# A change to a kernel

A Trainium2 kernel in raw Bass. Each change is traced through the code before it is run; then its result is given, and at the end why.

## The inputs

From the reference program:

~~~python
D_MODEL = 1024
BATCH = 1
SEQ = 128
DEPTH = 1
DEC_BATCH = 1
DEC_SEQ = 512
PAST_LEN = 128
GRID_W = 64
D_CONV = D_MODEL // 2
CONV_GROUPS = 8
CONV_WIDTH = 3
GLA_HEADS = 4
GLA_DV = (D_MODEL - D_CONV) // GLA_HEADS
GLA_DK = GLA_DV // 2
GLA_DK_TOT = GLA_HEADS * GLA_DK
GLA_DV_TOT = GLA_HEADS * GLA_DV
GLA_LOW_RANK = 16
GLA_TAU = 16.0
GLA_CHUNK = 64
N_EXPERTS = 16
EC_CAPACITY_FACTOR = 2
D_EXPERT = 1024
N_MOD = 6
EPS = 1e-6
SPLIT_SIZES = (D_CONV, D_CONV, D_CONV, GLA_DK_TOT, GLA_DK_TOT, GLA_DV_TOT, GLA_DV_TOT, 2 * GLA_LOW_RANK)
P_TOT = 3 * D_CONV + 2 * GLA_DK_TOT + 2 * GLA_DV_TOT + 2 * GLA_LOW_RANK
kernel_name = "hybrid_conv_gla_ec_moe_diffusion_step"
_drawn_inputs = setup_inputs
def setup_inputs(seed: int = 0) -> dict:
    key = jax.random.key(seed)
    ks = jax.random.split(key, 24)
    nrm = lambda k, shape, s: jax.random.normal(k, shape, jnp.float32) * s
    D = D_MODEL
    return {
        "x_prompt": nrm(ks[0], (BATCH, SEQ, D), 1.0),
        "x_sample": nrm(ks[1], (DEC_BATCH, DEC_SEQ, D), 1.0),
        "state_gla_fwd": nrm(ks[2], (DEC_BATCH, DEPTH, GLA_HEADS, GLA_DK, GLA_DV), 0.5),
        "state_gla_bwd": nrm(ks[3], (DEC_BATCH, DEPTH, GLA_HEADS, GLA_DK, GLA_DV), 0.5),
        "c": nrm(ks[4], (DEC_BATCH, D), 1.0),
        "c_ctx": nrm(ks[5], (D,), 1.0),
        "w_mod": nrm(ks[6], (DEPTH, D, N_MOD * D), 0.5 * D ** -0.5),
        "b_mod": nrm(ks[7], (DEPTH, N_MOD * D), 0.02),
        "g_norm1": 1.0 + nrm(ks[8], (DEPTH, D), 0.02),
        "g_norm2": 1.0 + nrm(ks[9], (DEPTH, D), 0.02),
        "w_in": nrm(ks[10], (DEPTH, D, P_TOT), D ** -0.5),
        "w_conv": nrm(ks[11], (DEPTH, CONV_WIDTH, D_CONV), CONV_WIDTH ** -0.5),
        "b_conv": nrm(ks[12], (DEPTH, D_CONV), 0.02),
        "w_a_up_f": nrm(ks[13], (DEPTH, GLA_LOW_RANK, GLA_DK_TOT), GLA_LOW_RANK ** -0.5),
        "b_a_f": 1.0 + nrm(ks[14], (DEPTH, GLA_DK_TOT), 0.5),
        "w_a_up_b": nrm(ks[15], (DEPTH, GLA_LOW_RANK, GLA_DK_TOT), GLA_LOW_RANK ** -0.5),
        "b_a_b": 1.0 + nrm(ks[16], (DEPTH, GLA_DK_TOT), 0.5),
        "g_gla_norm": 1.0 + nrm(ks[17], (DEPTH, GLA_HEADS, GLA_DV), 0.02),
        "w_out": nrm(ks[18], (DEPTH, D, D), D ** -0.5),
        "w_router": nrm(ks[19], (DEPTH, D, N_EXPERTS), D ** -0.5),
        "w_gate": nrm(ks[20], (DEPTH, N_EXPERTS, D, D_EXPERT), D ** -0.5),
        "w_up": nrm(ks[21], (DEPTH, N_EXPERTS, D, D_EXPERT), D ** -0.5),
        "w_down": nrm(ks[22], (DEPTH, N_EXPERTS, D_EXPERT, D), D_EXPERT ** -0.5),
        "g_final": 1.0 + nrm(ks[23], (D,), 0.02),
    }
def setup_inputs(seed=0):
    import zlib
    import numpy as np
    out = dict(_drawn_inputs(seed))
    spreads = {}
    factors = {'state_gla_fwd': 8.0,
     'state_gla_bwd': 8.0,
     'g_norm2': 7.779,
     'b_conv': 8.0,
     'g_gla_norm': 8.0,
     'g_final': 2.898}
    for name, (base, spread) in spreads.items():
        noise = np.random.default_rng([zlib.crc32(name.encode()), seed]).standard_normal(out[name].shape)
        drawn = base * np.exp(spread * noise) if base else spread * noise
        out[name] = __import__('jax').numpy.asarray(drawn.astype(out[name].dtype))
    for name, factor in factors.items():
        out[name] = (out[name] * factor).astype(out[name].dtype)
    return out
~~~

## The kernel

This version passes the check below. Parts that the changes do not touch are left out, as marked.

~~~python
from contextlib import ExitStack
import concourse.bass as bass
from concourse import mybir
F32 = mybir.dt.float32
F32R = mybir.dt.float32r
U32 = mybir.dt.uint32
I32 = mybir.dt.int32
ALU = mybir.AluOpType
ACT = mybir.ActivationFunctionType
AX = mybir.AxisListType
P = 128
D = 1024
KC = D // P
T_LAT, T_CTX = 512, 128
T = T_LAT + T_CTX
NT = T // P
HALF = T // 2
GRID_W = 64
CH = D // 2 // P
H, DK, DV = 4, 64, 128
# ... lines 21 to 24 left out
E = 16
CAP_L, CAP_C = 2 * T_LAT // E, 2 * T_CTX // E
SLOTS = CAP_L + CAP_C
# ... lines 28 to 34 left out
TURNS = RING_SLOTS + 2
RING_PLACES = (1, 2, 3, 7, 5, 0, 6, 4, 8, 9)
BY_ROWS = RING_PLACES.index(8)
SLOT = 4 * D * 4
RING = 229368 // 32 * 32 - RING_SLOTS * SLOT
A_X = WORK
# ... lines 41 to 55 left out
W_YT = A_P2
W_KS = W_YT + 10240
W_HI = W_YT + 20480
W_XR = W_HI + 16384
B_XS = A_P2
B_XT = B_XS + 8192
# ... lines 62 to 77 left out
def first_phase_jobs():
    jobs = ["prm", "xT0", "mod0a", "xT1", "mod2a", "xT2", "modT0a", "xT3", "modT2a", "xT4", "mod0b", "mod2b"]
    jobs += ["modT0b", "modT2b", "mod1a", "mod3a", "modT1a", "modT3a", "mod1b", "mod3b", "modT1b", "modT3b", "q0", "q1", "k0", "alow", "k1", "la0"]
    jobs += ["v0", "v1", "la1", "mod4", "v2", "mod9", "v3", "v4", "mod5", "prm2", "ks0", "ks1", "modT4", "modT9", "la2"]
    jobs += ["xc0", "xc1", "modT5", "xc2", "mod10", "xc3", "ks2", "modT10"]
    jobs += ["xv0", "la3", "xv1", "mod6", "xv2", "modT6", "xv3", "mod11", "ks3"]
# ... lines 84 to 103 stand in the diff
    at = CLAIMS.index
    def ended(pair):
        name = last[pair]
        return (-1, pair) if name is None else (at(HELD.get(name, name)), at(name) if name not in HELD else len(CLAIMS) + at(name))
    for name in CLAIMS:
        free = [p for p in range(4) if ended(p)[0] < at(name)]
        pair = FORCED[name] if name in FORCED else min(free, key=ended)
        PAIR[name], BEFORE[name] = pair, last[pair]
# ... lines 112 to 118 stand in the diff
         "mod7", "xb", "mod8", "wo0", "wo1"]
PLACES = [2, 5, 0, 1, 4, 1, 6, 0, 6, 0, 1, 6, 6, 0, 6, 1, 1, 0, 0, 1]
IN_COLS = {"xb": 0, "xc": 512, "xv": 1024, "qk": 1536, "v": 2048, "og": 2560}
CHUNK_UNITS = ["qk", "v", "xc", "xv", "og", "xb"]
QK_PARTS = {f"qk{q}": slice(2 * q, 2 * q + 2) for q in range(4)}
# ... lines 124 to 141 left out
def job(name):
    return JOBS.index(name)
def build(nc, x_prompt, x_sample, s_fwd, s_bwd, c, c_ctx, w_mod, b_mod, g_norm1, g_norm2, w_in, w_conv, b_conv,
# ... lines 145 to 147 left out
    with ctx:
        def at(name, offset, shape, dt=F32):
            return nc.alloc_sbuf_tensor_at(name, shape, dt, offset=offset)
        def sem(name):
            return ctx.enter_context(nc.semaphore(name))
# ... lines 153 to 161 left out
        x_sb = at("x_sb", A_X, [P, NT, D])
        ident = small("ident", [P, P])
# ... lines 164 to 170 left out
        rms = small("rms", [P, 6, NT])
        half_col = small("half_col", [P, 1])
        first_ctx = small("first_ctx", [CAP_C, 1], U32)
# ... lines 174 to 176 left out
        gather_idx = small("gather_idx", [P, E], U32)
        row_l = small("row_l", [P, E], U32)
        row_c = small("row_c", [P, E], U32)
        left_row_c = small("left_row_c", [P, 1], U32)
        gain = small("gain", [P, 2, E])
# ... lines 182 to 213 left out
        gate1b = at("gate1b", RING + 4 * SLOT + 8192, [P, 2, D])
        a_lowT = at("a_lowT", R_ALOW, [P, T])
        xr = at("xr", W_XR, [P, 2, D])
# ... lines 217 to 234 left out
        xT = at("xT", B_XT, [P, 2, KC, 96])
# ... lines 236 to 244 left out
        gate_l = at("gate_l", B_G2L, [P, 512])
        gate_c = at("gate_c", B_G2C, [P, 256])
        gfin_l = at("gfin_l", B_GFL, [P, 512])
        gfin_c = at("gfin_c", B_GFC, [P, 256])
# ... lines 249 to 255 stand in the diff
        topv_l = at("topv_l", RTK + 3072, [48, P])
        topv_c = at("topv_c", RTK + 3584, [E, P])
        topi_l = at("topi_l", RTK + 4096, [48, P], U32)
        topi_c = at("topi_c", RTK + 4608, [E, P], U32)
        selr = at("selr", RTK + 5120, [E, 5, P])
        pad_rows = at("pad_rows", RTK + 7680, [E, P])
        w_scaled = at("w_scaled", A_G2B + 4096, [P, KC, 2, 32])
        group_sum = at("group_sum", A_G2B + 6144, [P, E])
        parts = at("parts", A_G2B + 6656, [P, 2, P])
# ... lines 265 to 269 left out
        pairs = [ctx.enter_context(nc.psum_tensor(f"pair{i}", [P, 2 * 512], F32)) for i in range(4)]
# ... lines 271 to 292 left out
        x_in = [sem(f"x_in{t}") for t in range(NT)]
# ... lines 294 to 302 left out
        hn_out = [sem(f"hn_out{i}") for i in range(2)]
        read_by = {"prm": [(param_ready, 1)], "prm2": [(param_ready, 2)], "alow": [(alow_ready, 1)], "pT": [(probsT_ready, 1)]}
# ... lines 305 to 307 left out
        for t in range(NT):
# ... lines 309 to 311 left out
            read_by[f"o{t}"] = [(o_sq, t + 1), (o_norm, t + 1)]
            read_by[f"oT{t}"] = [(yb_ready, t + 1)]
# ... lines 314 to 326 stand in the diff
            read_by[f"la{h}"] = [(abs_ready, h + 1), (min_ready, h + 1)]
            read_by[f"ks{h}"] = [(ksT_ready, h + 1)]
# ... lines 329 to 342 left out
        def tile(t):
            return slice(t * P, (t + 1) * P)
        def tokens_raw(k):
            return raw[k // (KC // 2)][:, k % (KC // 2), :]
        def claim(pe, name):
            if BEFORE[name]:
                for signal, value in read_by[BEFORE[name]]:
                    pe.wait_ge(signal, value)
            return pairs[PAIR[name]]
        def claim_last(pe, pair):
            for signal, value in read_by[LAST_ON[pair]]:
                pe.wait_ge(signal, value)
        def result(eng, name):
            eng.wait_ge(job_done, job(name) + 1)
            return pairs[PAIR[name]]
# ... lines 358 to 377 left out
        def _(sp):
# ... lines 379 to 437 left out
            def load_rows(n):
                e, u = divmod(n, 6)
                half = u // 2 if u < 4 else u - 4
                w = (w_gate, w_up)[u % 2] if u < 4 else w_down
                src = w[0, e, half * 512:(half + 1) * 512, :]
                sp.dma_start(ring[n % TURNS].rearrange("p k n -> p (k n)"), src.rearrange("(p k) n -> p (k n)", p=P)
                             ).then_inc(w_full[n % TURNS], 16)
# ... lines 445 to 463 left out
            sp.wait_ge(wo_half, NT)
            load_rows(4)
# ... lines 466 to 474 stand in the diff
            sp.wait_ge(job_done, job("lg4") + 1)
# ... lines 476 to 496 left out
        def _(pool):
            g = nc.gpsimd
            steps = [0]
            def link(ins):
                steps[0] += 1
                ins.then_inc(pool_chain, 1)
                pool.wait_ge(pool_chain, steps[0])
# ... lines 504 to 517 left out
            link(g.affine_select(out=keep_f[:, :], in_=keep_f[:, :], compare_op=ALU.is_ge, fill=0.0, base=-1,
                                 pattern=[[1, P]], channel_multiplier=-1))
# ... lines 520 to 522 left out
            link(g.affine_select(out=keep_b[:, :], in_=keep_b[:, :], compare_op=ALU.is_ge, fill=0.0, base=-1,
                                 pattern=[[-1, P]], channel_multiplier=1))
            g.memset(keep_b[C:P, 0:C], 0.0).then_inc(mask_ready, 1)
            pool.wait_ge(mask_ready, 4)
            pool.wait_ge(job_done, job("la3") + 1)
# ... lines 528 to 533 stand in the diff
            g.memset(selr[:, 3:5, :], 0.0).then_inc(pad_ready, 1)
# ... lines 535 to 546 stand in the diff
            g.indirect_dma_start(xs[0:CAP_L, 0, :], None, hn[0:T_LAT, :],
                                 bass.IndirectOffsetOnAxis(ap=gather_idx[0:CAP_L, 0:1], axis=0)).then_inc(xs_full[0], 16)
            c = slice(NT - 1, NT)
            pool.wait_ge(ss_ready, 2 * NT)
            link(g.tensor_scalar(rms[:, 1, c], rms[:, 0, c], EPS, None, ALU.add))
# ... lines 552 to 558 stand in the diff
            def gather(e):
# ... lines 560 to 567 left out
            def add_rows(e):
# ... lines 569 to 571 left out
                    pool.wait_ge(y_added, 16 * e)
# ... lines 573 to 580 stand in the diff
            for e in range(E - 1):
# ... lines 582 to 585 left out
            g.indirect_dma_start(left_l[:, :], None, rows_l,
                                 bass.IndirectOffsetOnAxis(ap=row_l[:, E - 1:E], axis=0)).then_inc(left_in, 16)
            g.indirect_dma_start(left_c[:, :], None, rows_c,
                                 bass.IndirectOffsetOnAxis(ap=left_row_c[:, 0:1], axis=0)).then_inc(left_in, 16)
# ... lines 590 to 604 left out
        def _(act):
            a = nc.scalar
            steps = [0]
            def link(ins):
                steps[0] += 1
                ins.then_inc(act_chain, 1)
                act.wait_ge(act_chain, steps[0])
# ... lines 612 to 633 left out
            def square_sum(t):
                a.activation(xr[:, t % 2, :], x_sb[:, t, :], ACT.Square, scale=D ** -0.5, accum_out=rms[:, 0, t:t + 1]
                             ).then_inc(ss_ready, 1)
# ... lines 637 to 847 left out
            def mixed_hi(t):
                act.wait_ge(yb_ready, t + 1)
                act.wait_ge(ya_ready, CH)
                act.wait_ge(job_done, job("att4" if t < 2 else f"wo{t - 2}") + 1)
                a.activation(yT_hi[:, t % 2, :, :], yT[:, :, tile(t)], ACT.Copy).then_inc(yThi_ready, 1)
# ... lines 853 to 858 left out
            split_hi("wo0", 2)
            o_square(2)
# ... lines 861 to 868 stand in the diff
                split_hi("wo1", j)
            def second_norm(t):
# ... lines 871 to 873 left out
                a.activation(rms[:, 2, t:t + 1], rms[:, 0, t:t + 1], ACT.Sqrt, bias=eps_col[:, 0:1]).then_inc(root_ready, 1)
            def store_rows(t):
                act.wait_ge(xr_ready, NT + t + 1)
                act.dma_start(hn[tile(t), :], xr[:, t % 2, :]).then_inc(hn_out[t % 2], 16)
                act.dma_start(sum_l[tile(t), :], x_sb[:, t, :]).then_inc(sums_out[t], 16)
            def h2_turn(t, half=0):
                pp = result(act, f"x2T{t}")
                if t >= 2:
                    act.wait_ge(job_done, job(f"lg{t - 2}") + 1)
                rows = slice(KC // 2 * half, KC // 2 * half + KC // 2)
                a.activation(h2T[t % 2][:, rows, :], pp[:, 512 * half:512 * half + 512].rearrange("p (k n) -> p k n", n=P),
                             ACT.Copy).then_inc((h2_low, h2_high)[half], 1)
            def router_parts(t):
                act.wait_ge(job_done, job(f"lp{t}") + 1)
                if t >= 2:
                    act.wait_ge(job_done, job(f"lg{t - 2}") + 1)
                a.activation(parts[:, t % 2, :], pairs[PAIR[f"lg{t}"]][:, 0:P], ACT.Copy).then_inc(part_ready, 1)
            for t in range(NT - 1):
# ... lines 892 to 899 left out
                if t < NT - 2:
                    store_rows(t)
# ... lines 902 to 939 stand in the diff
                    ins.then_inc(xT_first if kk < KC - 1 else xT_lat, 1)
            def tokens(e, k):
# ... lines 942 to 945 left out
                ins.then_inc(xT_lat, 1)
            def final_root(lo, hi):
                act.wait_ge(fss_ready, hi)
                a.activation(rms[:, 2, lo:hi], rms[:, 0, lo:hi], ACT.Sqrt, bias=eps_col[:, 0:1]).then_inc(froot_ready, 1)
# ... lines 950 to 953 left out
            def last_square(kind):
                y, left = ((y_l, left_l), (y_c, left_c))[kind]
                act.wait_ge(last_added, kind + 1)
                a.activation(left[:, :], y[:, :], ACT.Square, scale=D ** -0.5,
                             accum_out=last[:, 0, kind:kind + 1]).then_inc(last_sq, 1)
# ... lines 959 to 962 left out
            def final_squares(lo, hi):
                for t in range(lo, hi):
# ... lines 965 to 967 left out
                    a.activation(xs_square[:, t % 2, :], x_sb[:, t, :], ACT.Square, scale=D ** -0.5,
                                 accum_out=rms[:, 0, t:t + 1]).then_inc(fss_ready, 1)
            def expert(e, k):
                if 0 < k < E - 1:
# ... lines 972 to 977 stand in the diff
                a.activation(in_fours(act_c[64:P, :]), ctx_ps[0:64, :].rearrange("p (q j) -> p j q", j=4), ACT.Silu
# ... lines 979 to 981 left out
                if k == E - 1:
# ... lines 983 to 990 left out
                    last_sqrt(0)
# ... lines 992 to 998 stand in the diff
                expert(e, e)
        @block.vector
        def _(dve):
            v = nc.vector
            steps = [0]
            def link(ins):
                steps[0] += 1
                ins.then_inc(dve_chain, 1)
                dve.wait_ge(dve_chain, steps[0])
# ... lines 1008 to 1038 left out
            def normalise(t):
                v.tensor_scalar(xr[:, t % 2, :].rearrange("p (h j q) -> p h j q", h=2, j=4),
                                x_sb[:, t, :].rearrange("p (h q j) -> p h j q", h=2, j=4), rms[:, 5, t:t + 1], None, ALU.mult
                                ).then_inc(xr_ready, 1)
# ... lines 1043 to 1360 left out
            def high_chunks(t):
                pp = result(dve, f"x2T{t}")
                if t >= 2:
                    dve.wait_ge(job_done, job(f"lg{t - 2}") + 1)
                v.tensor_copy(h2T[t % 2][:, KC // 2:, :], pp[:, 512:1024].rearrange("p (k n) -> p k n", n=P)
                              ).then_inc(h2_high, 1)
            def router_row(t):
                pp = result(dve, f"lg{t}")
                v.scalar_tensor_tensor(out=logits[:, t, :], in0=pp[:, 512:512 + E], scalar=rms[:, 5, t:t + 1],
                                       in1=shift_rows[:, vec(t), :], op0=ALU.mult, op1=ALU.add).then_inc(lg_ready, 1)
# ... lines 1371 to 1395 left out
            v.tensor_copy(parts[:, (NT - 2) % 2, :], pairs[PAIR[f"lg{NT - 2}"]][:, 0:P]).then_inc(part_ready, 1)
            router_row(NT - 2)
            def softmax(lo, hi, turn):
                tiles = slice(lo, hi)
                dve.wait_ge(lg_ready, hi)
                link(v.tensor_reduce(smax[:, 0, tiles], logits[:, tiles, :], AX.X, ALU.max))
                v.tensor_tensor(probs[:, tiles, :], logits[:, tiles, :],
                                smax[:, 0, tiles].unsqueeze(2).to_broadcast([P, hi - lo, E]), ALU.subtract
                                ).then_inc(smax_ready, 1)
                dve.wait_ge(exp_ready, turn)
                link(v.tensor_reduce(smax[:, 1, tiles], probs[:, tiles, :], AX.X, ALU.add))
                link(v.reciprocal(smax[:, 2, tiles], smax[:, 1, tiles]))
# ... lines 1408 to 1423 stand in the diff
                    if r == cap // 8 - 1:
                        link(ins)
                    else:
                        link(v.match_replace(rows, top_v[:, eight], rows, -1.0))
            def merge_halves():
# ... lines 1429 to 1434 left out
                link(v.tensor_tensor(merge[:, 2, :], merge[:, 2, :], merge[:, 3, :], ALU.mult))
# ... lines 1436 to 1482 stand in the diff
                src = pairs[2][:, :].rearrange("p (b n) -> p b n", b=2)[:, :, 0:4 * SLOTS].rearrange(
                    "p b (k s) -> p b k s", s=SLOTS)[:, :, :, CAP_L:SLOTS]
                dst = xT[:, 0, :, CAP_L:SLOTS].rearrange("p (b k) s -> p b k s", b=2)
                by = lambda ap: ap.rearrange("p (b k) v -> p b k v", b=2).to_broadcast([P, 2, 4, CAP_C])
                v.tensor_tensor(dst, src, by(scale2[:, :, 1:2]), ALU.mult).then_inc(xT_ctx, 1)
                dve.wait_ge(xT_ctx, 1)
                v.tensor_tensor(dst, dst, by(mod[:, 3 * KC:4 * KC, 1:2]), ALU.add).then_inc(xT_ctx, 1)
# ... lines 1490 to 1516 left out
            def expert(e, k):
# ... lines 1518 to 1531 left out
                for s in range(2):
# ... lines 1533 to 1538 stand in the diff
                    inverse_after(rms, slice(0, 3), rms[:, 0, 0:3], finv_ready)
# ... lines 1540 to 1583 left out
            dve.wait_ge(hn_out[0], 48)
            for b in range(2):
                v.tensor_copy(add_l[64 * b:64 * b + 64, :].rearrange("p (c n) -> p c n", c=2),
                              ident[64 * b:64 * b + 64, 64 * b:64 * b + 64].unsqueeze(1).to_broadcast([64, 2, 64]))
            for b in range(4):
# ... lines 1589 to 1595 stand in the diff
                if e == E - 1:
# ... lines 1597 to 1600 left out
        def _(pe):
            mm, turn = nc.tensor.matmul, nc.tensor.transpose
            def unit_wait(name):
                place, turns = unit_place(name)
                pe.wait_ge(p1_full[place], 16 * (turns + 1))
                return p1w[place]
            done = [0]
            def end(ins, name):
                assert JOBS[done[0]] == name, (JOBS[done[0]], name)
                done[0] += 1
                ins.then_inc(job_done, 1)
# ... lines 1612 to 1642 left out
            def turn_tile(t):
                pe.wait_ge(*((x2_ready, 2 * t + 2) if t < NT - 1 else (x2c_ready, 2)))
                turn_rows(f"x2T{t}", NT, x_sb[:, t], fours)
# ... lines 1646 to 1843 left out
            def gate_rows(which, chunk, v):
                pp = claim(pe, f"g{which}_{v}")
                for k in range(KC):
                    ins = turn(pp[:, tile(k)], mod[:, chunk + k, v:v + 1].to_broadcast([P, P]), ident[:, :])
                end(ins, f"g{which}_{v}")
# ... lines 1849 to 1888 left out
            def output_projection(t, half, rows=range(KC)):
                pe.wait_ge(yTlo_ready, t + 1)
                pe.wait_ge(wlo_ready, SPLITS.index((f"wo{half}", 3)) + 1)
                pp = claim(pe, f"wo{t}") if half == 0 and rows[0] == 0 else pairs[PAIR[f"wo{t}"]]
                for k in rows:
                    for i, (w, y) in enumerate(passes(wo_hi[half][:, k, :], w_lo[half][:, k, :],
                                                      yT_hi[:, t % 2, k, :], yT_lo[:, k, tile(t)])):
                        ins = mm(pp[:, half * 512:(half + 1) * 512], y, w, start=k == 0 and i == 0,
                                 stop=k == KC - 1 and i == 2)
                if rows[-1] == KC - 1:
                    if half == 1:
                        end(ins, f"wo{t}")
                    else:
                        ins.then_inc(wo_half, 1)
            def router(t):
                pe.wait_ge(h2_low, t + 1)
                pe.wait_ge(h2_high, t + 1)
                pp = claim(pe, f"lg{t}")
                for k in range(KC):
                    g = 32 * (k % 4)
                    ins = mm(pp[g:g + 32, 0:P], w_scaled[:, k, vec(t), :], h2T[t % 2][:, k, :], start=k < 4, stop=k >= 4)
                end(ins, f"lp{t}")
            def router_sum(t):
                pe.wait_ge(part_ready, t + 1)
                pp = pairs[PAIR[f"lg{t}"]]
                end(mm(pp[:, 512:512 + E], parts[:, t % 2, :], group_sum[:, :], start=True, stop=True), f"lg{t}")
# ... lines 1915 to 1936 left out
            output_projection(4, 0, range(1, 2))
# ... lines 1938 to 1944 stand in the diff
                for i, t in enumerate(tiles):
                    if i < 2:
                        ins = turn(pp[0:E, tile(i)], probs[:, t, :], ident[:, :])
                    else:
# ... lines 1949 to 1986 stand in the diff
                n = 6 * k + u
                slot = n % TURNS
                count = 16 * (n // TURNS + 1) + (48 if slot == BY_ROWS else 0)
                pe.wait_ge(w_full[slot], count)
# ... lines 1991 to 1996 left out
            def expert(e, k):
                xt = xT[:, k % 2]
                turns = k == E - 1
# ... lines 2000 to 2008 left out
                if k > 0:
                    pe.wait_ge(xT_lat, e + 1)
# ... lines 2011 to 2013 left out
                for half in range(2):
                    wg, wu = gate_up[half] = weights(e, k, 2 * half), weights(e, k, 2 * half + 1)
                    for j in range(4):
# ... lines 2017 to 2027 stand in the diff
                                ins = mm(ps[64 * n:64 * n + 64, :], xt[:, kk, 0:CAP_L], w[:, j, n * 512:(n + 1) * 512],
                                         start=kk == 0, stop=kk == KC - 1)
                    if half == 1:
                        ins.then_inc(gul_done, 1)
# ... lines 2032 to 2046 stand in the diff
                down = [None, None]
# ... lines 2048 to 2066 left out
            pe.wait_ge(pads_zero, 1)
            pe.wait_ge(xs_full[0], 16)
            claim_last(pe, 2)
            for kk in range(KC):
# ... lines 2071 to 2076 stand in the diff
            last_sum_of(1)
_INS = ["x_prompt", "x_sample", "state_gla_fwd", "state_gla_bwd", "c", "c_ctx", "w_mod", "b_mod", "g_norm1", "g_norm2",
# ... lines 2079 to 2096 left out
~~~

## The check

Each version is built for the chip and then run in the instruction-level simulator with its race detector on. The run must end, and the outputs must be finite and agree with the reference within bounds. A version can fail by a data race, a semaphore race, a deadlock, NaN or inf, wrong values, a read of memory that it has not written, or a refusal by the build. The simulator fills memory that was never written with NaN and refuses most reads of bytes that still belong to an earlier tile. The race detector takes semaphore waits and drains, with what follows from them, as order. Queue order serves between TensorE's matmuls and transposes, except in the row-tile case below; on another engine it does not order a compute instruction's write after an earlier compute instruction's read, whatever the distance. It also counts as data races, when nothing orders them, two engines on one PSUM bank and 32-partition quadrant, reads included; two matmuls from different row tiles of one tiling mode into one bank and quadrant; and two Pool instructions in which different Q7 cores both read or both write the same 16 partitions, the cores being counted from each operand's start partition. A wait on an engine's compute instruction covers its earlier compute instructions. Most reads of SBUF or PSUM bytes last written under another tensor's name are refused, padding included.

## Change 1, to the kernel above

~~~diff
--- before.py
+++ after.py
@@ -84,20 +84,21 @@
     jobs += ["og0", "modT11", "mod7", "kv0", "kv1", "og1", "kv2", "kv3", "og2", "modT7", "kv4", "og3"]
     jobs += ["xb0", "att0", "att1", "mod8", "xb1", "modT8", "rb", "o0", "att2", "rbT", "o1", "xb2", "att3", "oT0"]
     jobs += ["oT1", "o2", "att4", "xb3", "o3", "oT2", "g1_0", "o4", "oT3", "oT4"]
-    jobs += ["wo0", "wo1", "x2T0", "x2T1", "lp0", "wo2", "lg0", "lp1", "lg1", "x2T2", "wo3", "lp2", "lg2", "x2T3", "lp3", "lg3", "pT", "g1_1", "wo4", "g2_0", "g2_1",
-             "ixT", "x2T4", "lp4", "lg4", "pTc", "ixTc", "pcT"]
+    jobs += ["wo0", "wo1", "x2T0", "x2T1", "lp0", "wo2", "lg0", "lp1", "lg1", "x2T2", "wo3", "lp2", "lg2", "x2T3", "lp3", "lg3", "eR", "pT", "g1_1", "sel", "selg", "wo4", "g2_0",
+             "x2T4", "lp4", "lg4", "pTc", "ixTc", "ixT", "g2_1", "pcT"]
     return jobs
 KV_PAIRS = [(0, 7), (1, 6), (2, 5), (3, 4), (8, 9)]
 JOBS = first_phase_jobs()
 OPENED = ["q0", "q1", "k0"]
-LATE = ["wo0", "oT4", "wo1", "x2T0", "wo2", "x2T1", "lg0", "lg1", "wo3", "x2T2", "lg2", "wo4", "x2T3", "lg3", "pT", "g1_1"]
+LATE = ["wo0", "oT4", "wo1", "x2T0", "wo2", "x2T1", "lg0", "lg1", "wo3", "x2T2", "lg2", "wo4", "x2T3", "lg3", "eR", "pT", "g1_1", "sel"]
 HELD = {"q0": "modT3b", "q1": "modT3b", "k0": "modT3b", "mod5": "la2", "wo4": "pT"}
-FORCED = {"o0": 1, "att2": 0, "rbT": 3, "o1": 2, "xb2": 3, "att3": 0, "wo3": 1, "x2T2": 0, "lg2": 2, "wo4": 3, "x2T3": 0, "lg3": 1, "g2_0": 2, "g2_1": 1, "x2T4": 2, "g1_1": 0, "ixT": 0, "lg4": 3, "pTc": 1, "ixTc": 3, "pcT": 1}
+FORCED = {"o0": 1, "att2": 0, "rbT": 3, "o1": 2, "xb2": 3, "att3": 0, "wo3": 1, "x2T2": 0, "lg2": 2, "wo4": 3, "x2T3": 0, "lg3": 1, "eR": 1, "g1_1": 0, "sel": 1, "g2_0": 0, "x2T4": 1, "lg4": 3, "pTc": 1, "ixTc": 3, "ixT": 1, "g2_1": 3}
+UNCLAIMED = [f"lp{t}" for t in range(NT)] + ["selg", "pcT"]
 PAIR, BEFORE = {}, {}
 def claims_in_order():
     names = JOBS[:JOBS.index("modT0b")] + OPENED
     names += [n for n in JOBS[JOBS.index("modT0b"):JOBS.index("wo0")] if n not in OPENED and n not in LATE]
-    return names + LATE + [n for n in JOBS[JOBS.index("wo4") + 1:] if n != "lp4"]
+    return names + LATE + [n for n in JOBS[JOBS.index("wo4") + 1:] if n not in UNCLAIMED]
 CLAIMS = claims_in_order()
 def place_jobs():
     last = [None] * 4
@@ -112,7 +113,7 @@
         last[pair] = name
     return last
 LAST_ON = place_jobs()
-assert sorted(CLAIMS + [f"lp{t}" for t in range(NT)]) == sorted(JOBS)
+assert sorted(CLAIMS + UNCLAIMED) == sorted(JOBS)
 QUARTERS = ["0a", "2a", "0b", "2b", "1a", "3a", "1b", "3b"]
 MOD_ORDER = QUARTERS + [4, 9, 5, 10, 6, 11, 7, 8]
 UNITS = ["mod0", "mod2", "qk", "mod1", "mod3", "v", "mod4", "mod9", "mod5", "xc", "xv", "mod10", "mod6", "og", "mod11",
@@ -249,7 +250,13 @@
         add_l = at("add_l", B_ADD, [P, P])
         add_c = at("add_c", B_ADD + 512, [P, P])
         RTK = B_YL
-        probs = at("probs", RTK, [P, NT, E])
+        probs_t = at("probs", RTK, [P, NT, E + 1])
+        probs = probs_t[:, :, 0:E]
+        compared = [at(f"compared{k}", W_YT + 2560 * k, [P, T_LAT]) for k in range(5)]
+        ranks = at("ranks", W_YT + 2560 * 5, [P, 3, NT])
+        first_hot = at("first_hot", W_YT + 2560 * 6, [P, NT - 1, CAP_L])
+        lower = at("lower", W_YT + 2560 * 7, [P, P])
+        places = at("places", W_YT + 2560 * 7 + 512, [P, CAP_L])
         probsT = at("probsT", RTK + 512, [E, T])
         probs_half = at("probs_half", RTK + 512, [48, 2 * P])
         merge = at("merge", RTK + 1536, [E, 4, CAP_L])
@@ -314,13 +321,14 @@
             read_by[f"wo{t}"] = [(wo_read, 2 * t + 2)]
             read_by[f"x2T{t}"] = [(h2_low, t + 1), (h2_high, t + 1)]
             read_by[f"lg{t}"] = [(lg_ready, t + 1)]
-        read_by["wo4"] = [(wo4_read, 2)]
+        read_by["wo4"] = [(wo4_read, 1), (wo_read, 2 * NT - 1)]
+        read_by["eR"] = [(selr_ready, NT - 1)]
+        read_by["sel"] = [(idx_ready, 2)]
         read_by["rb"] = [(rb_ready, 1)]
         read_by["rbT"] = [(rb_ready, 2)]
         read_by["pTc"] = [(probsT_ready, 2)]
-        read_by["ixT"] = [(idx_ready, 1)]
-        read_by["ixTc"] = [(idx_ready, 2)]
-        read_by["pcT"] = [(idx_ready, 3)]
+        read_by["ixTc"] = [(idx_ready, 3)]
+        read_by["ixT"] = [(idx_ready, 4)]
         for i, n in enumerate(("q0", "q1", "k0", "k1")):
             read_by[n] = [(qk_first, i + 1), (qk_second, i + 1)]
         for h in range(H):
@@ -466,9 +474,9 @@
             sp.wait_ge(job_done, job("wo4") + 1)
             load_rows(5)
             sp.wait_ge(xs_full[0], 16)
+            load_rows(6)
             sp.wait_ge(ctx_scaled, 1)
             sp.dma_start(hn[tile(NT - 1), :], xr[:, 0, :]).then_inc(hn_out[0], 16)
-            load_rows(6)
             sp.wait_ge(x2c_ready, 2)
             load_rows(7)
             load_part(BY_ROWS, 3)
@@ -528,6 +536,13 @@
             for b in range(2):
                 g.memset(att_sb[b][:, :, :], 0.0).then_inc(mask_ready, 1)
             pool.wait_ge(mask_ready, 6)
+            pool.wait_ge(job_done, job("lg2") + 1)
+            g.iota(probs_t[:, :, E:E + 1], pattern=[[P, NT], [0, 1]], base=0, channel_multiplier=1,
+                   allow_small_or_imprecise_dtypes=True)
+            g.iota(places[:, :], pattern=[[1, CAP_L]], base=0, channel_multiplier=0, allow_small_or_imprecise_dtypes=True)
+            link(g.memset(lower[:, :], 1.0))
+            g.affine_select(out=lower[:, :], in_=lower[:, :], compare_op=ALU.is_ge, fill=0.0, base=-1,
+                            pattern=[[-1, P]], channel_multiplier=1).then_inc(pad_ready, 1)
             pool.wait_ge(wo_half, NT)
             link(g.iota(fill_rows[:, :], pattern=[[0, E]], base=0, channel_multiplier=1, allow_small_or_imprecise_dtypes=True))
             link(g.tensor_copy(gather_idx[:, :], fill_rows[:, :]))
@@ -535,12 +550,11 @@
             g.iota(pad_rows[:, :].rearrange("e (b s) -> e b s", s=32), pattern=[[1, 4], [4, 32]], base=4 * (T_CTX - CAP_C) + 4 * CAP_C,
                    channel_multiplier=0, allow_small_or_imprecise_dtypes=True).then_inc(pad_ready, 1)
             pool.wait_ge(g1_ready, 2)
-            for half in range(2):
-                cols = slice(512 * half, 512 * half + 512)
-                pool.wait_ge(wo4_read, half + 1)
-                link(g.tensor_tensor(xr[:, 0, cols], xr[:, 0, cols], gate1b[:, 1, cols], ALU.mult))
-                pool.wait_ge(x_in[NT - 1], 32)
-                g.tensor_tensor(x_sb[:, NT - 1, cols], x_sb[:, NT - 1, cols], xr[:, 0, cols], ALU.add).then_inc(x2c_ready, 1)
+            cols = slice(0, 512)
+            pool.wait_ge(wo4_read, 1)
+            link(g.tensor_tensor(xr[:, 0, cols], xr[:, 0, cols], gate1b[:, 1, cols], ALU.mult))
+            pool.wait_ge(x_in[NT - 1], 32)
+            g.tensor_tensor(x_sb[:, NT - 1, cols], x_sb[:, NT - 1, cols], xr[:, 0, cols], ALU.add).then_inc(x2c_ready, 1)
             pool.wait_ge(idx_ready, 1)
             pool.wait_ge(hn_out[0], 32)
             pool.wait_ge(hn_out[1], 32)
@@ -552,7 +566,7 @@
             g.tensor_tensor(rms[:, 3, c], rms[:, 1, c], half_col[:, :], ALU.pow).then_inc(rootc_ready, 1)
             pool.wait_ge(rootc_ready, 1)
             def gather_first():
-                pool.wait_ge(idx_ready, 2)
+                pool.wait_ge(idx_ready, 3)
                 pool.wait_ge(hn_out[0], 48)
                 g.indirect_dma_start(xs[CAP_L:SLOTS, 0, :], None, hn[:, :],
                                      bass.IndirectOffsetOnAxis(ap=first_ctx[0:CAP_C, 0:1], axis=0)).then_inc(xs_ctx, 16)
@@ -573,8 +587,9 @@
                 g.indirect_dma_start(sums, bass.IndirectOffsetOnAxis(ap=gather_idx[0:SLOTS, e:e + 1], axis=0), y_rows[:, :], None,
                                      compute_op=ALU.add).then_inc(y_added, 16)
             gather_first()
+            pool.wait_ge(idx_ready, 4)
             gather(1)
-            pool.wait_ge(idx_ready, 3)
+            pool.wait_ge(idx_ready, 5)
             for t in range(NT - 1):
                 pool.wait_ge(sums_out[t], 32)
             pool.wait_ge(sums_ctx, 32)
@@ -861,8 +876,8 @@
             doubled(4)
             split_hi("wo0", 3)
             o_square(3)
+            mixed_hi(0)
             gate_row("g1_0", 0, gate1b, g1_ready)
-            mixed_hi(0)
             mixed_hi(1)
             o_square(4)
             for j in range(4):
@@ -902,38 +917,24 @@
                     h2_turn(t)
                     if t:
                         router_parts(t)
-            def ctx_half(half):
-                pp = pairs[PAIR["wo4"]]
-                cols = slice(512 * half, 512 * half + 512)
-                act.wait_ge(*((wo_half, NT) if half == 0 else (job_done, job("wo4") + 1)))
-                a.activation(xr[:, 0, cols], pp[:, cols], ACT.Copy).then_inc(wo4_read, 1)
             act.wait_ge(smax_ready, 1)
             a.activation(probs[:, 0:NT - 1, :], probs[:, 0:NT - 1, :], ACT.Exp).then_inc(exp_ready, 1)
             store_rows(NT - 2)
             gate_row("g1_1", 1, gate1b, g1_ready)
             act.wait_ge(hn_out[0], 32)
             act.wait_ge(job_done, job("x2T2") + 1)
-            ctx_half(0)
-            ctx_half(1)
-            for v, (dst, n) in enumerate(((gate_l, 2), (gate_c, 4))):
+            act.wait_ge(wo_half, NT)
+            a.activation(xr[:, 0, 0:512], pairs[PAIR["wo4"]][:, 0:512], ACT.Copy).then_inc(wo4_read, 1)
+            def second_gate(v):
+                dst, n = ((gate_l, 2), (gate_c, 4))[v]
                 pp = result(act, f"g2_{v}")
                 for b in range(n):
                     rows = slice(P // n * b, P // n * b + P // n)
                     ins = a.activation(dst[rows, :], pp[rows, D // n * b:D // n * b + D // n], ACT.Copy)
                 ins.then_inc(g2_ready, 1)
-            act.wait_ge(x2c_ready, 2)
-            square_sum(NT - 1)
-            h2_turn(NT - 1)
-            h2_turn(NT - 1, 1)
-            router_parts(NT - 1)
-            act.wait_ge(rootc_ready, 2)
-            a.activation(xr[:, 0, :].rearrange("p (h j q) -> p h j q", h=2, j=4),
-                         x_sb[:, NT - 1, :].rearrange("p (h q j) -> p h j q", h=2, j=4), ACT.Copy,
-                         scale=rms[:, 5, NT - 1:NT]).then_inc(ctx_scaled, 1)
-            act.wait_ge(smax_ready, 2)
-            a.activation(probs[:, NT - 1, :], probs[:, NT - 1, :], ACT.Exp).then_inc(exp_ready, 1)
-            def first_tokens():
-                for kk in range(KC):
+            second_gate(0)
+            def first_tokens(lo, hi):
+                for kk in range(lo, hi):
                     act.wait_ge(xTp_done, kk // 4 + 1)
                     ins = a.activation(xT[:, 0, kk, 0:CAP_L], xT_ps(kk)[:, 0:CAP_L], ACT.Identity,
                                        bias=mod[:, 3 * KC + kk, 0:1], scale=scale2[:, kk, 0:1])
@@ -972,6 +973,8 @@
                     tokens(e + 1, k + 1)
                 act.wait_ge(gul_done, e + 1)
                 a.activation(in_fours(act_l[:, :]), gate_ps.rearrange("p (q j) -> p j q", j=4), ACT.Silu).then_inc(silu_lat, 1)
+                if k == 0:
+                    second_gate(1)
                 if k == E - 1:
                     final_squares(0, 1)
                 act.wait_ge(gu_used, 2 * e + 2)
@@ -992,7 +995,13 @@
                     final_scaled(4, 3)
                     last_square(1)
                     last_sqrt(1)
-            first_tokens()
+            first_tokens(0, 2)
+            h2_turn(NT - 1)
+            act.wait_ge(x2c_ready, 2)
+            square_sum(NT - 1)
+            first_tokens(2, KC)
+            act.wait_ge(smax_ready, 2)
+            a.activation(probs[:, NT - 1, :], probs[:, NT - 1, :], ACT.Exp).then_inc(exp_ready, 1)
             act.dma_start(sum_c[0:P, :], x_sb[:, NT - 1, :]).then_inc(sums_ctx, 16)
             act.dma_start(sum_c[P:P + PAD, :], x_sb[0:PAD, NT - 1, :]).then_inc(sums_ctx, 16)
             for e in range(E):
@@ -1408,16 +1417,66 @@
                 v.tensor_tensor(probs[:, tiles, :], probs[:, tiles, :],
                                 smax[:, 2, tiles].unsqueeze(2).to_broadcast([P, hi - lo, E]), ALU.mult
                                 ).then_inc(probs_ready, 1)
-                if turn == 1:
-                    normalise(NT - 2)
-                pp = result(dve, ("pT", "pTc")[turn - 1])
-                if turn == 1:
-                    v.tensor_copy(probs_half[:, :], pp[0:48, 0:2 * P]).then_inc(probsT_ready, 1)
-                else:
-                    v.tensor_copy(probsT[:, lo * P:hi * P], pp[0:E, 0:P]).then_inc(probsT_ready, 1)
-                dve.wait_ge(probsT_ready, turn)
-            def largest(rows, cap, top_v, top_i):
-                for r in range(cap // 8):
+            def first_ranks():
+                row = result(dve, "eR")[:, 0:T_LAT]
+                early = (None, compared[3][:, 0:P], compared[2][:, 0:2 * P], compared[3][:, P:4 * P])
+                late = (compared[1][:, :], compared[0][:, 0:3 * P], compared[2][:, 2 * P:4 * P], compared[0][:, 3 * P:4 * P])
+                dve.wait_ge(pad_ready, 1)
+                for t in range(NT - 1):
+                    ins = v.scalar_tensor_tensor(out=compared[4][:, tile(t)], in0=row[:, tile(t)], scalar=probs[:, t, 0:1],
+                                                 in1=lower[:, :], op0=ALU.is_equal, op1=ALU.mult, accum_out=ranks[:, 0, t:t + 1])
+                link(ins)
+                for t in range(1, NT - 1):
+                    ins = v.tensor_scalar(early[t], row[:, 0:P * t], probs[:, t, 0:1], ranks[:, 0, t:t + 1],
+                                          ALU.is_ge, ALU.add, accum_out=ranks[:, 1, t:t + 1])
+                link(ins)
+                for t in range(NT - 1):
+                    link(v.tensor_scalar(late[t], row[:, P * t:T_LAT], probs[:, t, 0:1],
+                                         ranks[:, 1 if t else 0, t:t + 1], ALU.is_gt, ALU.add, accum_out=ranks[:, 2, t:t + 1]))
+                    v.tensor_scalar(first_hot[:, t, :], places[:, :], ranks[:, 2, t:t + 1], None, ALU.is_equal).then_inc(selr_ready, 1)
+            def turned_probs():
+                pp = result(dve, "pT")
+                v.tensor_copy(probs_half[:, :], pp[0:48, 0:2 * P]).then_inc(probsT_ready, 1)
+                dve.wait_ge(probsT_ready, 1)
+            def first_chosen():
+                pp = pairs[PAIR["sel"]]
+                result(dve, "sel")
+                dve.wait_ge(pad_ready, 2)
+                v.tensor_copy(gather_idx[0:CAP_L, 0:1], pp[0:CAP_L, 0:1]).then_inc(idx_ready, 1)
+                dve.wait_ge(job_done, job("selg") + 1)
+                v.tensor_copy(gain[:, 0, 0:1], pp[:, 1:2]).then_inc(idx_ready, 1)
+            def ctx_high():
+                cols = slice(512, 1024)
+                pp = result(dve, "wo4")
+                dve.wait_ge(g1_ready, 2)
+                dve.wait_ge(hn_out[0], 32)
+                dve.wait_ge(x_in[NT - 1], 32)
+                v.tensor_tensor(xr[:, 0, cols], pp[:, cols], gate1b[:, 1, cols], ALU.mult).then_inc(wo_read, 1)
+                dve.wait_ge(wo_read, 2 * NT - 1)
+                v.tensor_tensor(x_sb[:, NT - 1, cols], x_sb[:, NT - 1, cols], xr[:, 0, cols], ALU.add).then_inc(x2c_ready, 1)
+            def ctx_parts():
+                dve.wait_ge(job_done, job(f"lp{NT - 1}") + 1)
+                v.tensor_copy(parts[:, (NT - 1) % 2, :], pairs[PAIR[f"lg{NT - 1}"]][:, 0:P]).then_inc(part_ready, 1)
+            def ctx_normal():
+                c = slice(NT - 1, NT)
+                dve.wait_ge(rootc_ready, 1)
+                link(v.tensor_tensor(rms[:, 4, c], rms[:, 3, c], rms[:, 3, c], ALU.mult))
+                link(v.tensor_tensor(rms[:, 4, c], rms[:, 4, c], rms[:, 1, c], ALU.mult))
+                link(v.tensor_scalar(rms[:, 4, c], rms[:, 4, c], -0.5, 1.5, ALU.mult, ALU.add))
+                v.tensor_tensor(rms[:, 5, c], rms[:, 3, c], rms[:, 4, c], ALU.mult).then_inc(rootc_ready, 1)
+                dve.wait_ge(rootc_ready, 2)
+                v.tensor_scalar(xr[:, 0, :].rearrange("p (h j q) -> p h j q", h=2, j=4),
+                                x_sb[:, NT - 1, :].rearrange("p (h q j) -> p h j q", h=2, j=4), rms[:, 5, c], None, ALU.mult
+                                ).then_inc(ctx_scaled, 1)
+            def ctx_largest():
+                pp = result(dve, "pTc")
+                v.tensor_copy(probsT[:, T_LAT:T], pp[0:E, 0:P]).then_inc(probsT_ready, 1)
+                dve.wait_ge(probsT_ready, 2)
+                largest(probsT[:, T_LAT:T], CAP_C, topv_c, topi_c, 0, CAP_C // 8)
+                v.tensor_scalar(selr[:, 4, CAP_L:SLOTS], topi_c[:, 0:CAP_C], float(T_LAT), None, ALU.add
+                                ).then_inc(selr_ready, 1)
+            def largest(rows, cap, top_v, top_i, lo, hi):
+                for r in range(lo, hi):
                     eight = slice(8 * r, 8 * r + 8)
                     link(v.max(top_v[:, eight], rows))
                     ins = v.max_index(top_i[:, eight], top_v[:, eight], rows)
@@ -1436,47 +1495,52 @@
                 v.tensor_tensor(selr[:, 4, 0:CAP_L], merge[:, 2, :], merge[:, 1, :], ALU.add).then_inc(selr_ready, 1)
             four = lambda ap: ap.rearrange("e (b s) -> e b s", s=32)
             dve.wait_ge(state_out, 32)
+            def rounds(lo, hi):
+                largest(probs_half[:, :], CAP_L, topv_l, topi_l, lo, hi)
             softmax(0, NT - 1, 1)
-            largest(probs_half[:, :], CAP_L, topv_l, topi_l)
-            dve.wait_ge(pad_ready, 1)
+            normalise(NT - 2)
+            first_ranks()
+            turned_probs()
+            first_chosen()
+            rounds(0, 2)
+            ctx_high()
+            v.memset(xT[:, 0, :, SLOTS:96], 0.0).then_inc(pads_zero, 1)
+            rounds(2, 3)
+            high_chunks(NT - 1)
+            rounds(3, 4)
+            ctx_parts()
+            ctx_normal()
+            router_row(NT - 1)
+            softmax(NT - 1, NT, 2)
+            rounds(4, 5)
+            ctx_largest()
+            rounds(5, 6)
+            pp = result(dve, "ixTc")
+            v.tensor_copy(first_ctx[:, :], pp[0:CAP_C, E:2 * E][:, 0:1]).then_inc(idx_ready, 1)
+            rounds(6, 8)
             merge_halves()
-            dve.wait_ge(job_done, job("wo4") + 1)
-            v.memset(xT[:, 0, :, SLOTS:96], 0.0).then_inc(pads_zero, 1)
-            pp = result(dve, "ixT")
-            v.tensor_copy(gather_idx[0:CAP_L, :], pp[0:CAP_L, 0:E]).then_inc(idx_ready, 1)
-            dve.wait_ge(selr_ready, 1)
+            dve.wait_ge(selr_ready, NT + 1)
             for b in range(2):
                 v.tensor_scalar(selr[:, 0, b * CAP_L:(b + 1) * CAP_L], selr[:, 4, 0:CAP_L], 2.0, float(b), ALU.mult, ALU.add)
                 v.tensor_tensor(selr[:, 1, b * CAP_L:(b + 1) * CAP_L], topv_l[0:E, 0:CAP_L], merge[:, 0, :], ALU.max)
-            dve.wait_ge(pad_ready, 2)
-            v.tensor_copy(selr[:, 2, :], pad_rows[:, :])
-            c = slice(NT - 1, NT)
-            dve.wait_ge(rootc_ready, 1)
-            link(v.tensor_tensor(rms[:, 4, c], rms[:, 3, c], rms[:, 3, c], ALU.mult))
-            link(v.tensor_tensor(rms[:, 4, c], rms[:, 4, c], rms[:, 1, c], ALU.mult))
-            link(v.tensor_scalar(rms[:, 4, c], rms[:, 4, c], -0.5, 1.5, ALU.mult, ALU.add))
-            v.tensor_tensor(rms[:, 5, c], rms[:, 3, c], rms[:, 4, c], ALU.mult).then_inc(rootc_ready, 1)
-            dve.wait_ge(rootc_ready, 2)
-            router_row(NT - 1)
-            softmax(NT - 1, NT, 2)
-            largest(probsT[:, T_LAT:T], CAP_C, topv_c, topi_c)
-            dve.wait_ge(selr_ready, 1)
-            dve.wait_ge(job_done, job("ixT") + 1)
-            v.tensor_scalar(selr[:, 4, CAP_L:SLOTS], topi_c[:, 0:CAP_C], float(T_LAT), None, ALU.add
-                            ).then_inc(selr_ready, 1)
+            dve.wait_ge(pad_ready, 3)
+            link(v.tensor_copy(selr[:, 2, :], pad_rows[:, :]))
             for b in range(4):
                 v.tensor_scalar(selr[:, 2, 32 * b:32 * b + CAP_C], topi_c[:, 0:CAP_C], 4.0, float(b), ALU.mult, ALU.add)
             v.tensor_copy(four(selr[:, 3, :])[:, :, 0:CAP_C],
                           topv_c[:, 0:CAP_C].unsqueeze(1).to_broadcast([E, 4, CAP_C])).then_inc(selr_ready, 1)
-            pp = result(dve, "ixTc")
-            v.tensor_copy(first_ctx[:, :], pp[0:CAP_C, E:E + 1])
+            pp = result(dve, "ixT")
+            v.tensor_copy(gather_idx[0:CAP_L, 1:E], pp[0:CAP_L, 1:E])
             v.tensor_copy(gather_idx[CAP_L:SLOTS, :], pp[CAP_L:SLOTS, 0:E]).then_inc(idx_ready, 1)
-            pp = result(dve, "pcT")
-            v.tensor_copy(row_l[:, :], pp[:, 0:E])
-            v.tensor_copy(row_c[:, :], pp[:, 2 * E:3 * E])
-            v.tensor_scalar(left_row_c[:, :], pp[:, 3 * E - 1:3 * E], float(4 * T_LAT), None, ALU.add)
-            v.tensor_copy(gain[:, :, :], pp[:, 0:4 * E].rearrange("p (q o e) -> p q o e", q=2, o=2)[:, :, 1, :]
-                          ).then_inc(idx_ready, 1)
+            def choice():
+                pp = pairs[2]
+                dve.wait_ge(job_done, job("pcT") + 1)
+                v.tensor_copy(row_l[:, :], pp[:, 0:E])
+                v.tensor_copy(row_c[:, :], pp[:, 2 * E:3 * E])
+                v.tensor_scalar(left_row_c[:, :], pp[:, 3 * E - 1:3 * E], float(4 * T_LAT), None, ALU.add)
+                v.tensor_copy(gain[:, 0, 1:E], pp[:, E + 1:2 * E])
+                v.tensor_copy(gain[:, 1, :], pp[:, 3 * E:4 * E]).then_inc(idx_ready, 1)
+                dve.wait_ge(idx_ready, 5)
             def first_ctx_tokens():
                 dve.wait_ge(xT_lat, 1)
                 dve.wait_ge(xTc_done, 1)
@@ -1533,6 +1597,8 @@
                     ins = turned(aTc, act_c, s, 4)
                 ins.then_inc(aTc_ready, 1)
                 if k == 0:
+                    choice()
+                    dve.wait_ge(g2_ready, 2)
                     tokens(e + 1, k + 1)
                 if k == E - 1:
                     dve.wait_ge(froot_ready, 1)
@@ -1589,7 +1655,6 @@
                 ins = v.tensor_copy(add_c[32 * b:32 * b + 32, :].rearrange("p (c n) -> p c n", c=4),
                               ident[32 * b:32 * b + 32, 32 * b:32 * b + 32].unsqueeze(1).to_broadcast([32, 4, 32]))
             ins.then_inc(tables_ready, 1)
-            dve.wait_ge(g2_ready, 2)
             first_ctx_tokens()
             dve.wait_ge(tables_ready, 1)
             for e in range(E):
@@ -1938,7 +2003,7 @@
             router(3)
             output_projection(4, 0, range(2, 3))
             router_sum(3)
-            output_projection(4, 0, range(3, 5))
+            output_projection(4, 0, range(3, 6))
             def turn_probs(name, turns, tiles):
                 pe.wait_ge(probs_ready, turns)
                 pp = claim(pe, name)
@@ -1949,38 +2014,43 @@
                         ins = mm(pp[32:32 + E, tile(i - 2)], probs[:, t, :], ident[:, :], start=True, stop=True)
                 end(ins, name)
             def turn_indices(name, turns):
-                pe.wait_ge(selr_ready, turns)
+                pe.wait_ge(selr_ready, NT - 1 + turns)
                 pp = claim(pe, name)
-                ins = turn(pp[:, 0:E], selr[:, 4, :], ident[0:E, 0:E])
-                if turns == 2:
+                if turns == 1:
                     ins = turn(pp[0:CAP_C, E:2 * E], selr[:, 4, CAP_L:SLOTS], ident[0:E, 0:E])
+                else:
+                    ins = turn(pp[:, 0:E], selr[:, 4, :], ident[0:E, 0:E])
                 end(ins, name)
             def turn_choice():
-                pe.wait_ge(selr_ready, 3)
-                pp = claim(pe, "pcT")
+                pe.wait_ge(selr_ready, NT + 2)
+                pe.wait_ge(xT_ctx, 2)
+                pp = pairs[2]
                 for q in range(4):
                     ins = turn(pp[:, q * E:(q + 1) * E], selr[:, q, :], ident[0:E, 0:E])
                 end(ins, "pcT")
+            def first_row():
+                pe.wait_ge(probs_ready, 1)
+                pp = claim(pe, "eR")
+                for t in range(NT - 1):
+                    ins = turn(pp[:, tile(t)], probs[:, t, 0:1].to_broadcast([P, P]), ident[:, :])
+                end(ins, "eR")
+            def choose_first():
+                pe.wait_ge(selr_ready, NT - 1)
+                pp = claim(pe, "sel")
+                for half in range(2):
+                    for t in range(NT - 1):
+                        ins = mm(pp[CAP_L * half:CAP_L * half + CAP_L, 0:2], first_hot[:, t, :], probs_t[:, t, E::-E],
+                                 start=t == 0, stop=t == NT - 2)
+                    end(ins, ("sel", "selg")[half])
+            first_row()
             turn_probs("pT", 1, range(NT - 1))
-            def keep_warm(name, count):
-                pp = claim(pe, name)
-                for _ in range(count):
-                    mm(pp[:, 0:P], ident[:, :], ident[:, :], start=True, stop=True)
             gate_rows(1, 2 * KC, 1)
-            output_projection(4, 0, range(5, KC))
-            output_projection(4, 1)
+            output_projection(4, 0, range(6, KC))
+            output_projection(4, 1, range(3))
+            choose_first()
+            output_projection(4, 1, range(3, KC))
             pe.wait_ge(mod_ready, 16)
             gate_rows(2, 5 * KC, 0)
-            gate_rows(2, 5 * KC, 1)
-            keep_warm("ixT", 7)
-            turn_indices("ixT", 1)
-            turn_tile(4)
-            keep_warm("lg4", 5)
-            router(4)
-            for _ in range(1):
-                mm(pairs[PAIR["lg4"]][:, 512:512 + P], ident[:, :], ident[:, :], start=True, stop=True)
-            router_sum(4)
-            keep_warm("pTc", 3)
             def turn_first_rows(kk, rows):
                 return turn(xT_ps(kk)[:, rows], xs[rows, 0, tile(kk)], ident[rows, rows])
             def weights(e, k, u):
@@ -2017,11 +2087,13 @@
                         kk = 4 * half + j
                         if k == 0:
                             if kk == 1:
+                                router(4)
+                            if kk == 2:
+                                router_sum(4)
+                            if kk == 3:
                                 turn_probs("pTc", 2, (NT - 1,))
-                            if kk == 3:
-                                turn_indices("ixTc", 2)
                             if kk == 5:
-                                turn_choice()
+                                turn_indices("ixTc", 1)
                             pe.wait_ge(*((xT_first, kk + 1) if kk < KC - 1 else (xT_lat, 1)))
                         for ps, w in ((gate_ps, wg), (up_ps, wu)):
                             for n in range(2):
@@ -2032,15 +2104,20 @@
                     if turns:
                         context_products(half)
                 if k == 0:
+                    turn_indices("ixT", 2)
+                    gate_rows(2, 5 * KC, 1)
+                    pe.wait_ge(xT_lat, 1)
                     pe.wait_ge(xs_ctx, 16)
-                    for kk in range(KC):
-                        ins = turn_first_rows(kk, slice(CAP_L, SLOTS))
+                    for c in range(KC):
+                        ins = turn_first_rows(c, slice(CAP_L, SLOTS))
                     ins.then_inc(xTc_done, 1)
                     claim_last(pe, 1)
-                    claim_last(pe, 3)
                 if not turns:
                     for half in range(2):
                         context_products(half)
+                if k == 0:
+                    turn_choice()
+                    claim_last(pe, 3)
                 if k > 0:
                     pe.wait_ge(yl_ready, e)
                     pe.wait_ge(yc_ready, e)
@@ -2071,6 +2148,7 @@
                 ins = turn_first_rows(kk, slice(0, CAP_L))
                 if kk % 4 == 3:
                     ins.then_inc(xTp_done, 1)
+            turn_tile(4)
             claim_last(pe, 0)
             for e in range(E):
                 expert(e, e)
~~~

### Trace

1. Hunks in order.
- JOBS, LATE, FORCED: adds eR, sel, selg; moves x2T4, lp4, lg4, pTc, ixTc, ixT, g2_1, pcT; pcT becomes unclaimed.
- Assertion: uses UNCLAIMED.
- Tensors: `probs_t` [P,5,17] at RTK, and `compared`, `ranks`, `first_hot`, `lower`, `places` over W_YT.
- read_by: wo4, eR, sel, ixTc, ixT.
- SP: `load_rows(6)` ahead of the ctx_scaled wait.
- Pool: iotas, `lower`, one more pad_ready; only the low half of the ctx add; idx_ready waits 3, 4, 5.
- ACT: mixed_hi(0) earlier; high ctx half and scaling removed; second_gate split; first_tokens split.
- DVE: first_ranks, first_chosen, ctx_high, ctx_parts, ctx_normal, split rounds, choice().
- PE: first_row, choose_first, ctx router inside expert 0, pcT into pairs[2]; keep_warm removed.

2. Placement. After lg3 the pairs end with x2T3 (0), lg3 (1), lg2 (2), wo4 (3, held to pT). eR is forced to 1. pT may take 0, 1 or 2; lg2 ended first, so it takes 2. Then g1_1 0, sel 1, g2_0 0, x2T4 1, lg4 3, pTc 1, ixTc 3, ixT 1, g2_1 3. LAST_ON is g2_0, ixT, pT, g2_1. CLAIMS plus lp0..lp4, selg, pcT equals JOBS.

3. Do PE `end` calls match JOBS? PE emits eR, pT, g1_1, sel, selg, wo4, g2_0, then x2T4 after the first turns. Expert 0 gives lp4 (kk=1), lg4 (2), pTc (3), ixTc (5), ixT, g2_1, pcT. This is the list. Rows 0..5, then 6..7 of half 0, then 0..2 and 3..7 of half 1 cover wo4.

4. selr_ready: first_ranks gives 4, ctx_largest 5, merge_halves 6, the last copy 7. PE waits 4, 5 (`NT - 1 + 1`), 6 and 7. DVE waits NT+1=6 after the merge. idx_ready: 1 sel, 2 gain, 3 first_ctx, 4 ixT, 5 choice; Pool waits 1, 3, 4, 5. pad_ready: lower 1, selr memset 2, pad_rows 3; DVE waits 1, 2, 3. wo_read: read_by puts wo3 at 8, and ctx_high makes 9 = 2*NT-1. All agree.

5. Do the W_YT overlays damage yT? A yT row is 640*4 = 2560 bytes, and tile 4 lies in bytes 2048..2559 of each row. compared[k] takes 2048 bytes of rows 0..4; ranks 60 bytes of row 5; first_hot 4*64*4=1024 of row 6; lower 512 and places 256 of row 7. None touches tile 4. Pool waits for lg2, which follows wo3 in PE order, so tiles 0..3 are no longer read. DVE starts after eR. Closed.

6. xs slot 0 covers W_YT bytes 0..4095 and is gathered before wo4 ends. It hits tile 4 only in row 0 (2048..2559). The gather waits idx_ready 1, which follows sel, issued after `output_projection(4, 1, range(3))`; matmuls complete in program order. Row 1's tile 4 starts at 4608. DVE's compared[0] and [1] writes precede idx_ready 1. xT begins at 8192; its memset follows `result(dve, "wo4")`, and ACT's writes follow xTp_done, which follows wo4. Closed.

7. Rank arithmetic. `lower` keeps 1 where p-j-1 >= 0, an earlier token. Equal-and-earlier in the tile, plus is_ge over earlier tiles, plus is_gt from the tile on gives a unique rank 0..511. This needs tensor_scalar's accum_out to be seeded by scalar2 and folded by op1; the Trainium skill does not say. The output slices are 128, 256, 384 early and 512, 384, 256, 128 late, all disjoint, so no unlinked overwrite occurs; ranks reads follow links. The places and probs_t iotas precede pad_ready 1 on Pool.

8. choose_first: `probs_t[:, t, E::-E]` takes elements 16 and 0, token number and probability. Output is 64 partitions at 0 and then at 64. DVE may read partitions 0..63 while selg writes 64..127 of the same bank; the Trainium skill's page on PSUM allows different quadrants of one bank at once. The gain column carries both halves as the old layout did, and slot order comes from the same ranks as gather_idx column 0. DVE's gather_idx write follows Pool's linked fill through pad_ready 2.

9. Context tile. ACT copies pair 3 bank 0 after wo_half while PE writes bank 1. DVE ctx_high reads bank 1 after wo4, with g1_ready 2, hn_out[0] 32 and x_in. x2c_ready reaches 2 only with both Pool and DVE, and every wait is for 2. square_sum writes xr slot 0 after x2c_ready 2; ctx_normal writes it after rootc_ready, which follows ss_ready. `claim` for lg4 waits wo4_read 1 and wo_read 9. Both banks are covered.

10. Deadlock? PE turns xs (pads_zero, xs_full), then x2T4 (x2c_ready 2). ACT does first_tokens(0,2), h2_turn(4), then square_sum and the rest. PE kk=1 needs h2_low and h2_high 5; kk=2 needs part_ready from ctx_parts, after lp4; kk=3 needs probs_ready 2, for which ACT's Exp follows first_tokens(2,KC), which needs only xTp_done 2. kk=5 needs ctx_largest. ixT needs the merge. g2_1 follows gul_done, so ACT reaches second_gate(1). gather_first needs hn_out[0] 48 from ctx_scaled on SP. claim_last(3) needs g2_ready 2. No cycle.

11. load_rows(6) no longer waits for ctx_scaled. SP has already waited for wo4; ring index 6 is place 6, gate1b lies in place 4 (index 7, still behind x2c_ready 2), and the parts of index 8 still follow lg4. Other tenants of place 6 are in left-out lines.

12. pcT in pairs[2]. PE waits `xT_ctx` 2, so the token reads are over; claim_last(1) stands before the context products and claim_last(3) before down. DVE reads pcT in choice(), after aTc_ready. Could a later PE write overwrite it first? Some lines of PE's `expert` and their waits are left out; `choice()` does precede DVE's own `tokens(1)`. Not settled by the printed lines.

13. Pool's iota into probs_t column 16 waits lg2, not state_out, while DVE waits state_out 32 before its probs writes. What the state DMA reads, and whether it lies at RTK, is left out. Pool's older writes at RTK+5120 and above also had no such wait. No printed line shows an overlap.

14. Weighing. Counts, placement, overlays and order close on printed lines. The riskiest new access is the early gather into xs over yT, closed by range(3) before sel with idx_ready 1. Remaining doubts are a data race on pair 2 or at RTK, both resting on left-out lines, and the accumulator seeding. The forecast is a pass with moderate confidence.

Verdict before the run: it passes the check (chance of passing: 62 in 100).

### Result

The version passed the check.

## Why change 1 passed

A near version failed with a data race:

~~~text
RaceCondition: Single-core race (core 0)
WRITE(compared_156) without proper synchronization with prior op WRITE(compared_156) which is DVE instruction #364, but this WRITE is only synchronized with DVE instructions through #363.
[cut]
~~~

From that version to this one:

~~~diff
--- before.py
+++ after.py
@@ -253,5 +253,5 @@
         probs_t = at("probs", RTK, [P, NT, E + 1])
         probs = probs_t[:, :, 0:E]
-        compared = at("compared", W_YT + 2560 * 4, [P, T_LAT])
+        compared = [at(f"compared{k}", W_YT + 2560 * k, [P, T_LAT]) for k in range(5)]
         ranks = at("ranks", W_YT + 2560 * 5, [P, 3, NT])
         first_hot = at("first_hot", W_YT + 2560 * 6, [P, NT - 1, CAP_L])
@@ -1420,15 +1420,17 @@
             def first_ranks():
                 row = result(dve, "eR")[:, 0:T_LAT]
+                early = (None, compared[3][:, 0:P], compared[2][:, 0:2 * P], compared[3][:, P:4 * P])
+                late = (compared[1][:, :], compared[0][:, 0:3 * P], compared[2][:, 2 * P:4 * P], compared[0][:, 3 * P:4 * P])
                 dve.wait_ge(pad_ready, 1)
                 for t in range(NT - 1):
-                    ins = v.scalar_tensor_tensor(out=compared[:, tile(t)], in0=row[:, tile(t)], scalar=probs[:, t, 0:1],
+                    ins = v.scalar_tensor_tensor(out=compared[4][:, tile(t)], in0=row[:, tile(t)], scalar=probs[:, t, 0:1],
                                                  in1=lower[:, :], op0=ALU.is_equal, op1=ALU.mult, accum_out=ranks[:, 0, t:t + 1])
                 link(ins)
                 for t in range(1, NT - 1):
-                    ins = v.tensor_scalar(compared[:, 0:P * t], row[:, 0:P * t], probs[:, t, 0:1], ranks[:, 0, t:t + 1],
+                    ins = v.tensor_scalar(early[t], row[:, 0:P * t], probs[:, t, 0:1], ranks[:, 0, t:t + 1],
                                           ALU.is_ge, ALU.add, accum_out=ranks[:, 1, t:t + 1])
                 link(ins)
                 for t in range(NT - 1):
-                    link(v.tensor_scalar(compared[:, P * t:T_LAT], row[:, P * t:T_LAT], probs[:, t, 0:1],
+                    link(v.tensor_scalar(late[t], row[:, P * t:T_LAT], probs[:, t, 0:1],
                                          ranks[:, 1 if t else 0, t:t + 1], ALU.is_gt, ALU.add, accum_out=ranks[:, 2, t:t + 1]))
                     v.tensor_scalar(first_hot[:, t, :], places[:, :], ranks[:, 2, t:t + 1], None, ALU.is_equal).then_inc(selr_ready, 1)
~~~

The rank comparisons could most easily have broken. In `first_ranks` each comparison must write a full elementwise `out`, although only `accum_out` is used, and the three `early` instructions carry no link between them.

In the near version they wrote `compared[:, 0:P * t]` for t = 1, 2, 3, so each overlapped the one before. The message reports a WRITE of `compared` against DVE #364, with synchronization only through #363. Likely #363 is the last `is_equal` instruction, which `link(ins)` covers, #364 is the t = 1 comparison, and the refused write is the t = 2 one. The other loops do not fit: the first writes disjoint `tile(t)` slices, and every comparison of the last is linked.

This version gives `early` the disjoint slices `compared[3][:, 0:P]`, `compared[2][:, 0:2 * P]` and `compared[3][:, P:4 * P]`. The `late` slices share no bytes with them or with each other.

The deciding rule comes from the check and the message: queue order on DVE does not order two overlapping writes. The five buffers fit because each takes 2048 bytes of a 2560-byte row. By the inferred layout of yT, that leaves the context tile alone while `wo4` still reads it.

The trace in hindsight. The forecast was right. Step 7 decided it: it lists the slices, finds them disjoint and concludes that "no unlinked overwrite occurs", exactly what the near version broke. Step 14 ranked the early gather higher.

Step 11 is false: "the parts of index 8 still follow lg4". `load_part(BY_ROWS, 3)` stands before `sp.wait_ge(job_done, job("lg4") + 1)`; it follows `x2c_ready` 2.

Steps 5 and 6 infer yT's layout from the offsets, its declaration being left out. Steps 11, 12 and 13 rest on left-out lines. The pass settles, for the simulator, the accumulator seeding of step 7 and the races doubted on pair 2 and at RTK; on the chip these are not run.

To carry over. When reductions with `accum_out` on VectorE share a scratch `out`, check that the outputs of unlinked instructions are disjoint, even if nothing reads them; the checker orders such writes only by a wait or drain.
